# Two-layer encoder with mLSTM, retention and latent-attention mixers and feed-forward blocks

A Trainium2 kernel in Tile, and a series of changes to it. Each change is traced through the code, then its result is given.

The kernel runs a two-layer encoder over 256 tokens of 2048 channels, with weights streamed in chunks that ScalarE and VectorE split into the F32R tiles `whi` and `wlo`. The main line (`nat`, `stat`, `ff_tile`, `product`) issues TensorE matmuls into PSUM banks of the pools `pm` and `pside`. Smaller pieces are generators in the list `side`, which `pump` steps by an estimated clock and `finish` forces to run. `make_xT` transposes `x` into `xbuf` through one of two `views` that start eight elements apart, and `token_scale` makes the reciprocal norms `rs` and their row copy. The framework derives semaphore waits from the traced accesses and hands out the slots of each tag.

## The inputs

The reference program's inputs, by name, type and shape:

~~~text
x: float32 [1, 256, 2048]
positions: int32 [1, 256]
g_mix: float32 [2, 2048]
w_in: float32 [2, 2048, 4432]
b_gates: float32 [2, 16]
w_conv: float32 [2, 3, 1024]
g_ml_out: float32 [2, 512]
g_ret_out: float32 [2, 512]
g_q_norm: float32 [2, 512]
w_q_up: float32 [2, 512, 1536]
g_kv_norm: float32 [2, 256]
w_kv_up: float32 [2, 256, 2048]
w_out: float32 [2, 2048, 2048]
g_ffn: float32 [2, 2048]
w_ff1: float32 [2, 2048, 8192]
w_ff2: float32 [2, 8192, 2048]
g_final: float32 [2048]
~~~

## The kernel

This version passes the check below. Parts that the changes do not touch are left out, as marked.

~~~python
import math
from contextlib import ExitStack
import numpy as np
import concourse.bass as bass
import concourse.tile as tile
from concourse import mybir
from concourse._compat import with_exitstack
F32 = mybir.dt.float32
F32R = mybir.dt.float32r
I32 = mybir.dt.int32
AF = mybir.ActivationFunctionType
ALU = mybir.AluOpType
AX = mybir.AxisListType
PSUM = bass.MemoryType.PSUM
P = 128
S = 256
D = 2048
DEPTH = 2
KT = D // P
IN_W = 4432
FF = 4 * D
NGRP = 8
CH = 1024
EPS = 1e-6
NEG = -1e30
ML_SCALE = 128 ** -0.5
MLA_SCALE = 192 ** -0.5
NRAW = 4
NHL = 4
C_MASK = 0
C_DEC = 256
C_SC = 768
C_FREQ = 784
C_W = 816
G_MIX, G_FFN, G_ML, G_RET, G_Q, G_KV, W_CONV, B_GATE, PAR_W = 0, 16, 32, 36, 40, 44, 46, 70, 86
SEVEN = (("b11", "b12"), (), ("b22",), (), (), ("b21",), ())
def seven(g, i, c):
    loads = []
    for name in SEVEN[i]:
        r, col = int(name[1]) - 1, int(name[2]) - 1
        loads.append((name, ([g * 8 + 4 * c + r, g * 8 + 4 * c + 2 + r], 512 * col, 512)))
    return {"prod": i, "half": c, "loads": loads}
def chunk_loads(chunk):
    return chunk["loads"] if isinstance(chunk, dict) else [("ring", chunk)]
def weight_plan():
    plan = []
    def nat(key, l, mat, kts, c0, w):
        per = max(1, CH // w)
        if not plan:
            kts0, kts = kts[:2], kts[2:]
            chunks = [([k], c0, w) for k in kts0]
        else:
            chunks = []
        chunks += [(kts[i:i + per], c0, w) for i in range(0, len(kts), per)]
        plan.append((key, l, mat, chunks))
    def stat(key, l, mat, kts, tiles):
        per = CH // P
        pairs = [(t, k) for t in tiles for k in kts]
        chunks = [pairs[i:i + per] for i in range(0, len(pairs), per)]
        plan.append((key, l, mat, chunks))
# ... lines 61 to 84 left out
        def ff1(f):
            stat(("ff1", f), l, "w_ff1", k16, [f])
# ... lines 87 to 100 left out
def chunk_width(chunk):
    if isinstance(chunk, tuple):
        return len(chunk[0]) * chunk[2]
    return len(chunk) * P
def in_columns():
    r = np.arange
    return np.concatenate([
        r(0, 1024), r(3600, 4112), r(4112, 4432), r(2048, 2064), r(2064, 2576),
        r(1024, 1536), r(2576, 3088), r(1536, 2048), r(3088, 3600)])
def q_up_columns():
    c = np.arange(1536).reshape(8, 192)
    return np.concatenate([c[:, :128].reshape(-1), c[:, 128:].reshape(-1)])
def kv_up_columns():
    c = np.arange(2048).reshape(8, 256)
    return np.concatenate([c[:, :128].reshape(-1), c[:, 128:].reshape(-1)])
# ... lines 116 to 166 left out
        def cols(name):
            return np.asarray(inputs[name])[l].reshape(-1, P).T
# ... lines 169 to 179 left out
class Stream:
# ... lines 181 to 193 left out
    def load(self, upto):
        while self.nload < min(upto, len(self.loads)):
            i = self.nload
            name, f = self.loads[i][0], self.sizes[i]
            if name in self.halves:
                if self.halves[name] == 2:
                    if name in self.held:
                        return
                    self.held[name] = self.big.tile([P, 2, CH], F32, name="s" + name,
# ... lines 203 to 206 left out
            else:
                if self.ring == self.used + NRAW:
                    return
                t = self.pool.tile([P, CH], F32, name=f"wraw{i}", tag="wraw", bufs=NRAW)
# ... lines 211 to 215 left out
    def source(self, i):
# ... lines 217 to 226 left out
        if p == 0:
            if h == 0:
                held["u"] = self.big.tile([P, 2, CH], F32, name="su", tag="big3")
# ... lines 230 to 234 left out
        elif p == 5:
            V.tensor_tensor(held["u"][:, h, :], held["u"][:, h, :], last, op=ALU.add)
        if last is not None:
            self.used += 1
            return last
        src = held[{1: "u", 2: "u", 3: "b22", 4: "b12", 6: "u"}[p]][:, h, :]
        if p == 4 and h == 1:
            del held["b12"], held["b22"]
        return src
    def prep(self, upto):
        while self.nprep < min(upto, len(self.items)):
            i = self.nprep
            raw = self.source(i)
            f = raw.shape[-1]
            hi = self.pool.tile([P, CH], F32R, name=f"whi{i}", tag="whi", bufs=NHL)
            lo = self.pool.tile([P, CH], F32R, name=f"wlo{i}", tag="wlo", bufs=NHL)
            self.nc.scalar.activation(hi[:, :f], raw, AF.Copy)
            self.nc.vector.tensor_tensor(lo[:, :f], raw, hi[:, :f].bitcast(F32), op=ALU.subtract)
            self.parts[i] = (hi, lo)
            self.nprep += 1
            self.load(self.upto[i] + NRAW)
    def get(self, i):
        self.prep(i + NHL - 1)
        self.parts.pop(i - 1, None)
        return self.parts[i]
@with_exitstack
def encoder_kernel(ctx: ExitStack, tc: tile.TileContext, xin, posin, w, par, const, gfin, out, dump=None):
    nc = tc.nc
    plan = weight_plan()
    one = ctx.enter_context(tc.tile_pool(name="one", bufs=1))
    wp = ctx.enter_context(tc.tile_pool(name="wp", bufs=4))
    ap = ctx.enter_context(tc.tile_pool(name="ap", bufs=1))
    sp = ctx.enter_context(tc.tile_pool(name="sp", bufs=2))
    pm = ctx.enter_context(tc.tile_pool(name="pm", bufs=4, space=PSUM))
    pside = ctx.enter_context(tc.tile_pool(name="pside", bufs=4, space=PSUM))
    dp = ctx.enter_context(tc.tile_pool(name="dp", bufs=2, space=bass.MemoryType.DRAM))
    ctx.enter_context(tc.manual_schedule())
    V, A, T = nc.vector, nc.scalar, nc.tensor
    ws = Stream(nc, wp, ap, w, plan)
    cst = one.tile([P, C_W], F32, name="cst")
    head = one.tile([P, P + DEPTH * PAR_W], F32, name="head")
    xx = one.tile([P, 2, D], F32, name="xx")
    x = [xx[:, t, :] for t in range(2)]
    xbuf = one.tile([P, KT * 2 * S + 16], F32R, name="xT")
    views = [xbuf[:, o:o + KT * 2 * S].rearrange("p (k a s) -> p k a s", k=KT, a=2) for o in (0, 8)]
    view = [0]
    pos = one.tile([P, 2], I32, name="pos")
    ss = one.tile([P, 2, 4], F32, name="ss")
    rs = one.tile([P, 2], F32, name="rs")
    one.tile([P, 24], F32, name="pad")
    cosf = one.tile([P, 2, 64], F32, name="cosf")
    sinf = one.tile([P, 2, 64], F32, name="sinf")
    krl = one.tile([P, S], F32R, name="krl")
    ident = head[:, :P]
    prm = head[:, P:].rearrange("p (l c) -> p l c", l=DEPTH)
    nc.sync.dma_start(out=head, in_=par)
    c0 = 0
    for i, cw in enumerate((256, 256, 512, 512, 512)):
        nc.sync.dma_start(out=xx[:, :, c0:c0 + cw],
                          in_=xin[:, c0:c0 + cw].rearrange("(t p) c -> p t c", p=P))
        c0 += cw
        ws.load(i + 1)
    nc.sync.dma_start(out=pos, in_=posin)
    nc.sync.dma_start(out=cst, in_=const)
    nc.gpsimd.memset(krl.bitcast(F32), 0.0)
    warm = sp.tile([P, 512], mybir.dt.bfloat16, name="warm", tag="junk", bufs=1)
    V.memset(warm, 0.0)
    wps = pm.tile([P, 512], F32, name="wps", tag="m")
    for _ in range(8):
        T.matmul(wps, lhsT=warm[:, :P], rhs=warm, start=True, stop=True)
    def bank(name):
        return pside.tile([P, 512], F32, name=name, tag="s")
    def sumsq(src, acc, width):
        junk = sp.tile([P, 512], mybir.dt.bfloat16, name="junk", tag="junk", bufs=1)
        A.activation(junk[:, :width], src, AF.Square, accum_out=acc)
    def rsqrt(dst, src, n, scale):
        nt = sp.tile([P, 3, n], F32, name="nt", tag=f"nt{n}", bufs=2 if n == 2 else 1)
        v, y, a = nt[:, 0, :], nt[:, 1, :], nt[:, 2, :]
        iv = a.bitcast(I32)
        V.tensor_scalar(v, src, scale, EPS, op0=ALU.mult, op1=ALU.add)
        V.tensor_scalar(iv, v.bitcast(I32), 1, None, op0=ALU.arith_shift_right)
        V.tensor_scalar(y.bitcast(I32), iv, -1.0, float(0x5f3759df), op0=ALU.mult, op1=ALU.add)
        for it in range(3):
            yield 1.0
            V.tensor_tensor(a, y, y, op=ALU.mult)
            V.scalar_tensor_tensor(a, a, -0.5, v, op0=ALU.mult, op1=ALU.mult)
            V.scalar_tensor_tensor(dst if it == 2 else y, a, 1.5, y, op0=ALU.add, op1=ALU.mult)
    def split(*items):
        for hi, lo, src, *g in items:
            A.activation(hi, src, AF.Copy, **({"scale": g[0]} if g else {}))
        for hi, lo, src, *g in items:
            if g:
                V.scalar_tensor_tensor(lo, src, g[0], hi.bitcast(F32), op0=ALU.mult, op1=ALU.subtract)
            else:
                V.tensor_tensor(lo, src, hi.bitcast(F32), op=ALU.subtract)
    def tr(dst, src, n=P):
        T.transpose(dst, src, ident[:n, :n])
    def mm(ps, lhsT, rhs, start=True, stop=True):
        T.matmul(ps, lhsT=lhsT, rhs=rhs, start=start, stop=stop)
    side = []
    now = [0.0]
    class Task:
        def __init__(self, gen, after, delay):
            self.gen, self.after, self.delay = gen, after, delay
            self.n, self.done, self.ready = 0, False, None
        def free(self):
            for d in self.after:
                d, n = d if isinstance(d, tuple) else (d, 1 << 30)
                if not d.done and d.n < n:
                    return False
            if self.ready is None:
                self.ready = now[0] + self.delay
            return True
        def step(self):
            try:
                w = next(self.gen)
                self.n += 1
                self.ready = now[0] + (1.0 if w is None else w)
            except StopIteration:
                self.done = True
                side.remove(self)
        def finish(self, n=1 << 30):
            for d in self.after:
                d, m = d if isinstance(d, tuple) else (d, 1 << 30)
                d.finish(m)
            while not self.done and self.n < n:
                self.step()
    def add(gen, after=(), delay=0.0):
        t = Task(gen, list(after), delay)
        side.append(t)
        return t
    def pump(us, most=2):
        now[0] += us
        for t in list(side):
            if most and t.free() and t.ready <= now[0]:
                t.step()
                most -= 1
    def finish(t):
        t.finish()
    chunk_no = [0]
    def nat_steps(chunks, ps, lh, ll, base, first, last):
        n = sum(len(c[0]) for c in chunks)
        j = 0
        for kts, _, cw in chunks:
            hi, lo = ws.get(chunk_no[0])
            for i, k in enumerate(kts):
                whi, wlo = hi[:, i * cw:(i + 1) * cw], lo[:, i * cw:(i + 1) * cw]
                st, en = first and j == 0, last and j == n - 1
                ha, la = lh(k), ll(k)
                for t in range(2):
                    tk = slice(t * P, (t + 1) * P)
                    mm(ps[t][:, :cw], ha[:, tk], whi, st, False)
                    mm(ps[t][:, :cw], ha[:, tk], wlo, False, False)
                    mm(ps[t][:, :cw], la[:, tk], whi, False, en)
                j += 1
                pump(6 * cw / 2400)
            chunk_no[0] += 1
    def nat(chunks, lh, ll, evac):
        ps = [pm.tile([P, 512], F32, name="pm", tag="m") for _ in range(2)]
        nat_steps(chunks, ps, lh, ll, 0, True, True)
        evac(ps)
    def stat(chunks, kts, rh, rl, dst):
        for c in chunks:
            hi, lo = ws.get(chunk_no[0])
            for i, (t, k) in enumerate(c):
                whi, wlo = hi[:, i * P:(i + 1) * P], lo[:, i * P:(i + 1) * P]
                o = dst(t)
                ha, la = rh(k), rl(k)
                mm(o, whi, ha, k == kts[0], False)
                mm(o, whi, la, False, False)
                mm(o, wlo, ha, False, k == kts[-1])
                if i % 4 == 3:
                    pump(12 * 256 / 2400)
            chunk_no[0] += 1
    xt_task = {}
    def xboth(k):
        if k // 4 in xt_task:
            xt_task[k // 4].finish(1 + k % 4 // 2)
        return views[view[0]][:, k, :, :]
    def xh(k):
        return xboth(k)[:, 0, :]
    def xl(k):
        return xboth(k)[:, 1, :]
    def make_xT(b, g0, l, wait):
        xT = views[1 if g0 == G_FFN else 0]
        for pr in range(2):
            ps = bank("xt")
            for j in range(2):
                k = 4 * b + 2 * pr + j
                for t in range(2):
                    tr(ps[:, j * S + t * P:j * S + (t + 1) * P], x[t][:, k * P:(k + 1) * P])
            k = 4 * b + 2 * pr
            split(*[(xT[:, k + j, 0, :], xT[:, k + j, 1, :], ps[:, j * S:(j + 1) * S],
                     prm[:, l, g0 + k + j:g0 + k + j + 1]) for j in range(2)])
            yield 0.8 if pr == 0 else wait
        for t in range(2):
            sumsq(x[t][:, b * 512:(b + 1) * 512], ss[:, t, b:b + 1], 512)
    def token_scale():
        tot = sp.tile([P, 2], F32, name="tot", tag="tot")
        V.tensor_reduce(tot, ss, axis=AX.X, op=ALU.add)
        yield from rsqrt(rs, tot, 2, 1.0 / D)
        yield 1.0
        rsb = sp.tile([P, 2, P], F32, name="rsb", tag="rsb", bufs=1)
        ps = bank("rsb")
        for t in range(2):
            tr(ps[:, t * P:(t + 1) * P], rs[:, t:t + 1].broadcast_to([P, P]))
        V.tensor_copy(hflat(rsb), ps[:, :S])
        scale_rows.append(rsb)
    def new_xT(b, g0, l, wait=0.8):
        xt_task[b] = add(make_xT(b, g0, l, wait), [(xt_task[b - 1], 2)] if b else [])
        if b == 3:
            xt_last[:] = [add(token_scale(), xt_task.values(), 1.2)]
    xt_last = []
    scale_rows = []
    def rope_tables():
        TWO_PI = 2 * math.pi
        pf = sp.tile([P, 2], F32, name="pf", tag="sqf", bufs=1)
        ang = sp.tile([P, 2, 32], F32, name="ang", tag="pT", bufs=1)
        kk = ap.tile([P, 2, 32], F32, name="kk", tag="kr")
        kh = sp.tile([P, 2, 32], F32, name="kh", tag="rp1", bufs=1)
        V.tensor_copy(pf, pos)
        freq = cst[:, C_FREQ:C_FREQ + 32]
        for t in range(2):
            V.tensor_scalar(ang[:, t, :], freq, pf[:, t:t + 1], None, op0=ALU.mult)
        magic = 1.5 * 2 ** 23
        yield 2.4
        V.tensor_scalar(kk, ang, 1.0 / TWO_PI, magic, op0=ALU.mult, op1=ALU.add)
        V.tensor_scalar(kk, kk, magic, None, op0=ALU.subtract)
        V.tensor_scalar(kh, kk, 1.0 / 2048, magic, op0=ALU.mult, op1=ALU.add)
        V.tensor_scalar(kh, kh, magic, 2048.0, op0=ALU.subtract, op1=ALU.mult)
        V.tensor_tensor(kk, kk, kh, op=ALU.subtract)
        yield
        rem = TWO_PI
        parts = []
        for _ in range(4):
            m, e = math.frexp(rem)
            q = math.ldexp(math.floor(m * 2 ** 11) / 2 ** 11, e)
            parts.append(q)
            rem -= q
        for q in parts:
            yield 2.4
            V.scalar_tensor_tensor(ang, kh, -q, ang, op0=ALU.mult, op1=ALU.add)
            V.scalar_tensor_tensor(ang, kk, -q, ang, op0=ALU.mult, op1=ALU.add)
        V.tensor_scalar(ang, ang, 3.1415925, -3.1415925, op0=ALU.min, op1=ALU.max)
        yield
        A.activation(sinf[:, :, 0:32], ang, AF.Sin)
        A.activation(kk, ang, AF.Sin, scale=0.5)
        V.tensor_scalar(sinf[:, :, 32:64], sinf[:, :, 0:32], -1.0, None, op0=ALU.mult)
        V.tensor_tensor(kk, kk, kk, op=ALU.mult)
        for i in range(2):
            V.tensor_scalar(cosf[:, :, i * 32:(i + 1) * 32], kk, -2.0, 1.0, op0=ALU.mult, op1=ALU.add)
        yield
    def rope(dst, src, t, n):
        t1 = sp.tile([P, 512], F32, name="rp1", tag="rp1", bufs=1)[:, :n * 64]
        t2 = ap.tile([P, 512], F32, name="rp2", tag="sgx")[:, :n * 64]
        c = cosf[:, t, :].unsqueeze(1).broadcast_to([P, n, 64])
        s = sinf[:, t, :].unsqueeze(1).broadcast_to([P, n, 64])
        r3 = lambda a: a.rearrange("p (h c) -> p h c", c=64)
        dst = dst if len(dst.shape) == 3 else r3(dst)
        V.tensor_tensor(r3(t1), r3(src), c, op=ALU.mult)
        V.tensor_tensor(r3(t2), r3(src), s, op=ALU.mult)
# ... lines 496 to 498 left out
        V.tensor_tensor(d4[:, :, 1, :], a4[:, :, 1, :], b4[:, :, 0, :], op=ALU.add)
    def hflat(tl):
        return tl.rearrange("p a b -> p (a b)")
    def layer(l):
        g = prm[:, l, :]
        L = {}
        view[0] = 0
        def ev_cq(ps):
            L["cq"] = ap.tile([P, 2, 512], F32, name="cq", tag="nat", bufs=2)
            L["sq"] = sp.tile([P, 2, 2], F32, name="sq", tag="sq", bufs=1)
            for t in range(2):
                A.activation(L["cq"][:, t, :], ps[t], AF.Copy, scale=rs[:, t:t + 1])
                sumsq(L["cq"][:, t, :], L["sq"][:, 0, t:t + 1], 512)
        def cq_task():
            cq = L["cq"]
            L["chi"] = ap.tile([P, 6, S], F32R, name="chi", tag="hhi", bufs=2)
            L["clo"] = ap.tile([P, 6, S], F32R, name="clo", tag="hlo", bufs=2)
            r = sp.tile([P, 2], F32, name="rcq", tag="rcq", bufs=1)
# ... lines 517 to 520 left out
            for pr in range(2):
                ps = bank("cqt")
                for j in range(2):
                    k = 2 * pr + j
                    for t in range(2):
                        tr(ps[:, j * S + t * P:j * S + (t + 1) * P], cq[:, t, k * P:(k + 1) * P])
                split(*[(L["chi"][:, k, :], L["clo"][:, k, :], ps[:, (k % 2) * S:(k % 2 + 1) * S],
                         g[:, G_Q + k:G_Q + k + 1]) for k in (2 * pr, 2 * pr + 1)])
                yield 1.5
        def ev_ckv(ps):
            L["ckv"] = ap.tile([P, 2, 512], F32, name="ckv", tag="nat", bufs=2)
            L["gt"] = sp.tile([P, 2, 16], F32, name="gt", tag="gt", bufs=1)
            for t in range(2):
                A.activation(L["ckv"][:, t, :320], ps[t][:, :320], AF.Copy, scale=rs[:, t:t + 1])
                V.scalar_tensor_tensor(L["gt"][:, t, :], ps[t][:, 320:336], rs[:, t:t + 1],
                                       g[:, B_GATE:B_GATE + 16], op0=ALU.mult, op1=ALU.add)
                sumsq(L["ckv"][:, t, :256], L["sq"][:, 1, t:t + 1], 256)
        def ckv_task():
            ckv = L["ckv"]
            r = sp.tile([P, 2], F32, name="rckv", tag="rckv", bufs=1)
# ... lines 541 to 551 left out
            kr = ap.tile([P, 2, P], F32, name="kr", tag="kr")
            krh = L["krh"] = ap.tile([P, S], F32R, name="krh", tag="krh")
# ... lines 554 to 562 left out
        def qr_task():
            qr = L["qr"]
            qd = ap.tile([P, 2, 8, 2, 64], F32, name="qd", tag="hlo", bufs=2)
# ... lines 566 to 570 left out
            qrT = L["qrT"] = ap.tile([P, 8, S], F32R, name="qrT", tag="hhi", bufs=2)
# ... lines 572 to 581 left out
        def mla_head(h):
            qT, kT, qrT, krh, v = L["qT"], L["kT"], L["qrT"], L["krh"], L["v"]
            if h == 0:
                L["y1"] = (ap.tile([P, 8, S], F32R, name="yhi1", tag="hhi", bufs=2),
                           ap.tile([P, 8, S], F32R, name="ylo1", tag="hlo", bufs=2))
# ... lines 587 to 594 left out
            mx = sp.tile([P, 4], F32, name="mx", tag="mx")
            sm = sp.tile([P, 4], F32, name="sm", tag="sm")
# ... lines 597 to 599 left out
            pr = sp.tile([P, 2, S], F32, name="pr", tag="pr")
# ... lines 601 to 612 left out
            pT = sp.tile([P, 2, S], F32, name="pT", tag="pT", bufs=1)
# ... lines 614 to 619 left out
        def gate_task():
# ... lines 621 to 627 left out
            R = lambda n, w, tag: ap.tile([4, w], F32, name=n, tag=tag)
# ... lines 629 to 647 left out
            def seg(tl, d, ch):
                a = tl[:, d * S + ch * P:d * S + (ch + 1) * P]
                return a if d == 0 else a[:, ::-1]
# ... lines 651 to 662 left out
            sc = sp.tile([4, 4], F32, name="gsc", tag="gsc", bufs=1)
# ... lines 664 to 676 left out
            L["Mx"] = dp.tile([4, 512], F32, name="mx_rows")
# ... lines 678 to 680 left out
            yield 3.7
            ps = bank("gcol")
            for i in range(4):
                tr(ps[:, 4 * i:4 * i + 4], c[:, i * P:(i + 1) * P], 4)
                tr(ps[:, 16 + 4 * i:20 + 4 * i], ene[:, i * P:(i + 1) * P], 4)
            for d in range(2):
                tr(ps[:, 32 + 4 * d:36 + 4 * d], wend[:, d * P:(d + 1) * P], 4)
            L["col"] = sp.tile([P, 40], F32, name="col", tag="col", bufs=1)
            V.tensor_copy(L["col"], ps[:, :40])
        def ev_qk(i, pr, ps):
            if "mt" not in L:
                L["mt"] = ap.tile([P, 2, 4, S], F32, name="mt", tag="hlo", bufs=2)
            V.tensor_tensor(L["mt"][:, i, 2 * pr:2 * pr + 2, :], ps.rearrange("p (a b) -> p a b", a=2),
                            hflat(scale_rows[-1]).unsqueeze(1).broadcast_to([P, 2, S]), op=ALU.mult)
        def conv_task(i):
            xt = L["mt"][:, i]
            o = ap.tile([P, 4, S], F32, name="mqk", tag=f"mqk{i}")
# ... lines 698 to 707 left out
            for j in range(2):
                sg = ap.tile([P, 512], F32, name="sg", tag="sgx")
                o2 = hflat(o[:, 2 * j:2 * j + 2, :])
                A.activation(sg, o2, AF.Sigmoid)
                yield 1.2
                V.scalar_tensor_tensor(o2, o2, ML_SCALE if i == 0 else 1.0, sg, op0=ALU.mult, op1=ALU.mult)
        def ev_mlv(ps):
            finish(gat)
            v = ap.tile([P, 1088], F32, name="mlv", tag="mlv")[:, :1032].rearrange("p (a b c) -> p a b c", a=2, b=4)
            L["mlv"] = v
            nc.gpsimd.memset(v[:, :, :, 128:129].rearrange("p a b c -> p (a b c)"), 1.0)
            for t in range(2):
                A.activation(v[:, t, :, 0:128], ps[t].rearrange("p (h c) -> p h c", h=4), AF.Copy,
                             scale=rs[:, t:t + 1])
        def ml_head(h):
            qT, kT, v, col, mx = L["mT", 0], L["mT", 1], L["mlv"], L["col"], L["Mx"]
            if "hy" not in L:
                L["hy"] = ap.tile([P, 2, 2, 4, P], F32, name="hy", tag="big1")
                L["hs"] = sp.tile([P, 2, 4], F32, name="hs", tag="hs", bufs=1)
            hb, hs = L["hy"][:, 0], L["hs"]
            wt = sp.tile([P, 768], F32, name="wt", tag="pr")
            nc.scalar.dma_start(out=wt[:, :512], in_=mx[h:h + 1, :].broadcast_to([P, 512]))
            yield 4.0
            for i, j, d in ((4, 2, 1), (5, 1, 0), (0, 0, 0), (3, 3, 1)):
# ... lines 732 to 736 left out
            yield 1.2
            ps = bank("st")
            for t in range(2):
                mm(ps[:, t * S:(t + 1) * S], kT[:, h, t * P:(t + 1) * P], qT[:, h, :], True, True)
            yield 1.2
            V.tensor_tensor(wt[:, :512], wt[:, :512], ps, op=ALU.mult)
# ... lines 743 to 746 left out
            for d, terms in enumerate((((0, 0, 0), (1, 0, 1), (1, 1, 5)), ((0, 0, 4), (0, 1, 2), (1, 1, 3)))):
                pn.append(bank("num"))
                for j, (l_, s_, i) in enumerate(terms):
                    mm(pn[d][:, l_ * 129:(l_ + 1) * 129], wt[:, i * P:(i + 1) * P], v[:, s_, h, :],
                       j == 0 or terms[j - 1][0] != l_, j == 2 or terms[j + 1][0] != l_)
                yield 1.2
            dn = sp.tile([P, 8], F32, name="dn", tag="dn")
# ... lines 754 to 766 left out
        def ev_gate(name, silu):
            def ev(ps):
                o = ap.tile([P, 2, 512], F32, name=name, tag="nat", bufs=2)
                L[name] = o
                for t in range(2):
                    A.activation(o[:, t, :], ps[t], AF.Sigmoid, scale=rs[:, t:t + 1])
                    if silu:
                        V.scalar_tensor_tensor(o[:, t, :], ps[t], rs[:, t:t + 1], o[:, t, :],
                                               op0=ALU.mult, op1=ALU.mult)
            return ev
        def y0():
            if "y0" not in L:
                L["y0"] = (ap.tile([P, 8, S], F32R, name="yhi0", tag="hhi", bufs=2),
                           ap.tile([P, 8, S], F32R, name="ylo0", tag="hlo", bufs=2))
            return L["y0"]
        def head_out(src, stat_, gate, k0, g0):
            yhi, ylo = y0()
            r = sp.tile([P, 2, 4], F32, name="hr", tag="hr", bufs=1)
# ... lines 785 to 800 left out
        def ev_rqk(ps):
            L["rqk"] = ap.tile([P, 2, 512], F32, name="rqk", tag="rqk")
            for t in range(2):
                A.activation(L["rqk"][:, t, :], ps[t], AF.Copy, scale=rs[:, t:t + 1])
        def rqk_task():
            for t in range(2):
                rope(L["rqk"][:, t, :], L["rqk"][:, t, :], t, 8)
                yield 2.5
        def ev_rv(ps):
            L["rv"] = ap.tile([P, 2, 512], F32, name="rv", tag="rv")
            for t in range(2):
                A.activation(L["rv"][:, t, :], ps[t], AF.Copy, scale=rs[:, t:t + 1])
        def ret_task():
            rqk, v = L["rqk"], L["rv"]
            big = ap.tile([P, 3, 512], F32, name="rsc", tag="big3")
            sc, rT = big[:, 0:2, :], big[:, 2, :].rearrange("p (a b) -> p a b", a=2)
            qz = ap.tile([P, 2, 4, S], F32, name="rq", tag="big2")
# ... lines 818 to 839 left out
            R = ap.tile([P, 2, 2, P], F32, name="rR", tag="sgx")
# ... lines 841 to 853 left out
            L["ys"] = sp.tile([P, 2, 4], F32, name="ys", tag="ys", bufs=1)
        def ret_head(h):
# ... lines 856 to 861 left out
            sd = sp.tile([P, 2, P], F32, name="sd", tag="pT", bufs=1)
# ... lines 863 to 884 left out
        L["qT"] = ap.tile([P, 8, S], F32, name="qT", tag="big1")
        L["kT"] = ap.tile([P, 8, S], F32, name="kT", tag="big2")
        L["v"] = ap.tile([P, 2, 1024], F32, name="v", tag="big3")
        for h in range(0, 8, 4):
            ps = [pm.tile([P, 512], F32, name="pm", tag="m") for _ in range(2)]
# ... lines 890 to 894 left out
            def ev_v(ps):
                for t in range(2):
                    A.activation(L["v"][:, t, b * 512:(b + 1) * 512], ps[t], AF.Copy)
            nat(take(), chi(4), clo(4), ev_v)
        for h in range(0, 8, 2):
            ps = pm.tile([P, 512], F32, name="pm", tag="m")
            stat(take(), [0, 1, 2, 3], chi(0), clo(0), lambda t: ps[:, (t - h) * S:(t - h + 1) * S])
            A.activation(hflat(L["qT"][:, h:h + 2, :]), ps, AF.Copy)
        def ev_qr(ps):
            L["qr"] = ap.tile([P, 2, 512], F32, name="qr", tag="nat", bufs=2)
            for t in range(2):
                A.activation(L["qr"][:, t, :], ps[t], AF.Copy)
# ... lines 907 to 914 left out
        for i in range(2):
            chunks = take()
            pss = []
            for pr in range(2):
                ps = pm.tile([P, 512], F32, name="pm", tag="m")
                stat(chunks[4 * pr:4 * pr + 4], list(range(16)), xh, xl,
                     lambda t: ps[:, t % 2 * S:(t % 2 + 1) * S])
                pss.append(ps)
            finish(qrt)
            for pr in range(2):
                ev_qk(i, pr, pss[pr])
            cv.append(add(conv_task(i), [rqt, gat] + cv, 2.0))
        nat(take(), xh, xl, ev_mlv)
        mlh = []
        for h in range(4):
            dep = [cv[1], gat, heads[-1]] if h == 0 else [(mlh[-1], 3)] + [(t, 7) for t in mlh[-2:-1]]
            mlh.append(add(ml_head(h), dep, 2.0))
        nat(take(), xh, xl, ev_rv)
        ret = add(ret_task(), [rqt, cv[1], heads[-1]], 2.0)
        reth = []
        for h in range(4):
            reth.append(add(ret_head(h), [ret, (mlh[0], 2)] + reth[-1:]))
        def ev_so(ps):
            ev_gate("so", False)(ps)
        nat(take(), xh, xl, ev_so)
        mlo = add(late(lambda: head_out(L["hy"][:, 0], L["hs"], L["so"], 0, G_ML)), [mlh[-1]], 2.0)
        nat(take(), xh, xl, ev_gate("sg_r", True))
        reto = add(late(lambda: head_out(L["hy"][:, 1], L["ys"], L["sg_r"], 4, G_RET)), [mlo, reth[-1]], 2.0)
        def yh(k):
            finish(heads[k - 8] if k >= 8 else mlo if k < 4 else reto)
            return (L["y0"] if k < 8 else L["y1"])[0][:, k % 8, :]
        def yl(k):
            return (L["y0"] if k < 8 else L["y1"])[1][:, k % 8, :]
        def ev_x(b):
            def ev(ps):
                xs = slice(b * 512, (b + 1) * 512)
                for t in range(2):
                    V.tensor_tensor(x[t][:, xs], ps[t], x[t][:, xs], op=ALU.add)
            return ev
        pss = [[pm.tile([P, 512], F32, name="pm", tag="m") for _ in range(2)] for _ in range(2)]
        for b in range(2):
            nat_steps(take(), pss[b], yh, yl, 0, True, False)
        for b in range(2):
            nat_steps(take(), pss[b], yh, yl, 0, False, True)
            ev_x(b)(pss[b])
            new_xT(b, G_FFN, l)
        for b in range(2, 4):
            nat(take(), yh, yl, ev_x(b))
            new_xT(b, G_FFN, l)
        view[0] = 1
        hts, qs, fs, evs = {}, {}, {}, {}
        def ff_evac(f, ps):
            gi, i = divmod(f, 8)
            if i == 0:
                hts[gi] = (ap.tile([P, 8, S], F32R, name="hhi", tag="hhi", bufs=2),
                           ap.tile([P, 8, S], F32R, name="hlo", tag="hlo", bufs=2))
            if i % 4 == 0:
                qs[gi, i // 4] = ap.tile([P, 4, S], F32, name="fq", tag="nat", bufs=2)
            hh, hl = hts[gi]
            q = qs[gi, i // 4][:, i % 4, :]
            r = sp.tile([P, S], F32, name="fr", tag="pr")
            u = sp.tile([P, S], F32, name="fu", tag="pT", bufs=1)
            A.activation(r, ps[:, S:], AF.Copy)
            V.tensor_tensor(r, ps[:, :S], r, op=ALU.add)
            yield 1.0
            if f == 0:
                finish(xt_last[-1])
            V.scalar_tensor_tensor(u, r, 0.0, hflat(scale_rows[-1]), op0=ALU.max, op1=ALU.mult)
            yield 1.0
            A.activation(q, u, AF.Square)
            yield 1.0
            split((hh[:, i, :], hl[:, i, :], q))
        def new_evac(f, ps):
            evs[f] = add(ff_evac(f, ps), [evs[f - 1]] if f else [])
        def ff_sums(gi, j):
            if j == 0:
                fs[gi] = [[ap.tile([P, 2, 4, P], F32R, name=f"s{n}{i}", tag=tag) for n, tag in (("hi", th), ("lo", tl))]
                          for i, (th, tl) in enumerate((("rqk", "rv"), ("mqk0", "mqk1")))]
            v = qs[gi, j].rearrange("p (a b) (t c) -> p a b t c", b=2, t=2)
            a11, a21, a12, a22 = v[:, :, 0, 0, :], v[:, :, 0, 1, :], v[:, :, 1, 0, :], v[:, :, 1, 1, :]
            s = ap.tile([P, 4, 2, P], F32, name="fsum", tag="g_eu")
            V.tensor_tensor(s[:, 0], a22, a21, op=ALU.subtract)
            V.scalar_tensor_tensor(s[:, 1], a11, -1.0, s[:, 0], op0=ALU.mult, op1=ALU.subtract)
            yield 1.2
            V.scalar_tensor_tensor(s[:, 2], s[:, 1], -1.0, a12, op0=ALU.mult, op1=ALU.subtract)
            V.tensor_tensor(s[:, 3], a11, a21, op=ALU.subtract)
            for i in range(2):
                yield 1.2
                hi, lo = (t[:, :, 2 * j:2 * j + 2, :] for t in fs[gi][i])
                split((hi, lo, s[:, 2 * i:2 * i + 2]))
        def ff_tile(ps, chunk, first, last):
            hi, lo = ws.get(chunk_no[0])
            for j, (_, k) in enumerate(chunk):
                whi, wlo = hi[:, j * P:(j + 1) * P], lo[:, j * P:(j + 1) * P]
                both = xboth(k)
                end = last and j == len(chunk) - 1
                if end:
                    mm(ps[:, :S], wlo, both[:, 0, :], False, False)
                mm(ps, whi, hflat(both), first and j == 0, end)
                if not end:
                    mm(ps[:, :S], wlo, both[:, 0, :], False, False)
                if j % 4 == 3:
                    pump(12 * 256 / 2400)
            chunk_no[0] += 1
        def ff1(f):
            ps = bank("f")
            for half, chunk in enumerate(take()):
                ff_tile(ps, chunk, half == 0, half == 1)
            new_evac(f, ps)
        pa = {}
        def product(gi, i):
            hh, hl = hts[gi]
            acc = i in (0, 2, 4, 6)
            if i in (0, 1):
                pa[i] = bank("pa" if i == 0 else "pd")
            elif i == 5:
                pa[1] = bank("pe")
            ps = pa[0 if acc else 1]
            raw = {0: (0, 0), 5: (1, 0), 6: (1, 1)}
            if i not in raw:
                a, j = {1: (0, 0), 2: (0, 1), 3: (1, 0), 4: (1, 1)}[i]
                if i == 1:
                    sums[gi, 1].finish()
                hi, lo = fs[gi][a]
            for c in take():
                whi, wlo = ws.get(chunk_no[0])
                for e in range(2):
# ... lines 1042 to 1048 left out
                    wh, wl = whi[:, e * 512:(e + 1) * 512], wlo[:, e * 512:(e + 1) * 512]
                    st = i in (0, 1, 5) and kp == 0
                    T.matmul(ps, lhsT=ha, rhs=wh, start=st, stop=False, skip_group_check=True)
                    T.matmul(ps, lhsT=ha, rhs=wl, start=False, stop=False, skip_group_check=True)
                    T.matmul(ps, lhsT=la, rhs=wh, start=False, stop=kp == 3, skip_group_check=True)
                    pump(3 * 512 / 2400)
                chunk_no[0] += 1
# ... lines 1056 to 1059 left out
                V.tensor_tensor(xs, xs, ps, op=op)
        def hk(gi, part):
            def get(k):
                evs[k].finish()
                return hts[gi][part][:, k % 8, :]
            return get
        ps = [bank("f") for i in range(2)]
        for half in range(2):
            for t in range(2):
                ff_tile(ps[t], take()[0], half == 0, half == 1)
                if half == 1:
                    new_evac(t, ps[t])
        sums = {}
        keep = []
        for f in range(2, 8):
            ff1(f)
            if f == 5:
                sums[0, 0] = add(ff_sums(0, 0), [evs[3]])
        sums[0, 1] = add(ff_sums(0, 1), [evs[7], sums[0, 0]])
        for gi in range(NGRP - 1):
            more = gi + 1 < NGRP - 1
            for i in range(8):
                ff1((gi + 1) * 8 + i)
                if i < 7:
                    product(gi, i)
                if not keep:
                    keep += [[pm.tile([P, 512], F32, name="pk", tag="m") for _ in range(2)] for _ in range(2)]
                nat_steps(take(), keep[i // 4], hk(gi, 0), hk(gi, 1), 0, gi == 0 and i % 4 == 0,
                          i == 7 and not more and l == DEPTH - 1)
                if more and i == 5:
                    sums[gi + 1, 0] = add(ff_sums(gi + 1, 0), [evs[(gi + 1) * 8 + 3]])
            if more:
                sums[gi + 1, 1] = add(ff_sums(gi + 1, 1), [evs[(gi + 1) * 8 + 7], sums[gi + 1, 0]])
        if l == DEPTH - 1:
            ev_x(3)(keep[1])
        gi = NGRP - 1
        lh, ll = hk(gi, 0), hk(gi, 1)
        for b in range(4):
            if l == DEPTH - 1 and b == 3:
                last_block(take(), lh, ll)
                return
            ps = keep[b - 2] if b >= 2 else [bank("pb") for t in range(2)]
            nat_steps(take(), ps, lh, ll, 0, b < 2, True)
            ev_x(b)(ps)
            if l + 1 < DEPTH:
                new_xT(b, G_MIX, l + 1)
            else:
                add(final_part(b))
    def late(f):
        yield from f()
    fin = {}
    def final_part(b):
        if b == 0:
            fin["g"] = ap.tile([P, D], F32, name="gf", tag="big1")
            nc.scalar.dma_start(out=fin["g"], in_=gfin)
        xs = slice(b * 512, (b + 1) * 512)
        yield 2.0
        for t in range(2):
            sumsq(x[t][:, xs], ss[:, t, b:b + 1], 512)
        yield 4.0
        for t in range(2):
            V.tensor_tensor(x[t][:, xs], x[t][:, xs], fin["g"][:, xs], op=ALU.mult)
    def last_block(chunks, lh, ll):
        parts = []
        for c in chunks:
            hi, lo = ws.get(chunk_no[0])
            chunk_no[0] += 1
            parts += [(k, hi[:, i * 512:(i + 1) * 512], lo[:, i * 512:(i + 1) * 512]) for i, k in enumerate(c[0])]
        sq = sp.tile([P, 2, 5], F32, name="sqf", tag="sqf", bufs=1)
        for t in range(2):
            tot, v, root = sq[:, t, 2:3], sq[:, t, 3:4], sq[:, t, 4:5]
            tk = slice(t * P, (t + 1) * P)
            for hf in range(2):
                cs = slice(hf * 256, hf * 256 + 256)
                xs = slice(1536 + hf * 256, 1792 + hf * 256)
                ps = pm.tile([P, 512], F32, name="pm", tag="m")[:, :256]
                for k, whi, wlo in parts:
                    st, en = k == parts[0][0], k == parts[-1][0]
                    mm(ps, lh(k)[:, tk], whi[:, cs], st, False)
                    mm(ps, lh(k)[:, tk], wlo[:, cs], False, False)
                    mm(ps, ll(k)[:, tk], whi[:, cs], False, en)
                    pump(3 * 256 / 2400)
                V.tensor_tensor(x[t][:, xs], ps, x[t][:, xs], op=ALU.add)
                sumsq(x[t][:, xs], sq[:, t, hf:hf + 1], 256)
                if hf == 0:
                    while side:
                        side[0].finish()
                else:
                    V.tensor_reduce(tot, ss[:, t, 0:3], axis=AX.X, op=ALU.add)
                    V.tensor_tensor(tot, tot, sq[:, t, 0:1], op=ALU.add)
                    V.tensor_scalar(tot, tot, 1.0 / D, EPS, op0=ALU.mult, op1=ALU.add)
                    A.activation(root, sq[:, t, 1:2], AF.Sqrt, scale=1.0 / D, bias=tot)
                    V.scalar_tensor_tensor(v, sq[:, t, 1:2], 1.0 / D, tot, op0=ALU.mult, op1=ALU.add)
            r = rs[:, t:t + 1]
            V.reciprocal(r, root)
            V.tensor_tensor(tot, r, r, op=ALU.mult)
            V.scalar_tensor_tensor(tot, tot, -0.5, v, op0=ALU.mult, op1=ALU.mult)
            V.scalar_tensor_tensor(r, tot, 1.5, r, op0=ALU.add, op1=ALU.mult)
            tok = slice(t * P, (t + 1) * P)
            for i, b in enumerate((1, 0, 3, 2)):
                xs = x[t][:, b * 512:(b + 1) * 512]
                if b == 1:
                    V.tensor_scalar(xs, xs, r, None, op0=ALU.mult)
                elif b == 3:
                    V.scalar_tensor_tensor(xs, xs, r, fin["g"][:, 1536:], op0=ALU.mult, op1=ALU.mult)
                else:
                    A.activation(xs, xs, AF.Copy, scale=r)
                nc.sync.dma_start(out=out[tok, b * 512:(b + 1) * 512], in_=xs)
    for b in range(4):
        new_xT(b, G_MIX, 0, 5.0)
    ws.prep(1)
    xt_task[0].finish(1)
    tables = [add(rope_tables(), [xt_task[3]])]
    for l in range(DEPTH):
        layer(l)
def device_arrays(inputs):
    return {
        "x": np.ascontiguousarray(np.asarray(inputs["x"]).reshape(S, D)),
        "pos": np.ascontiguousarray(np.asarray(inputs["positions"]).reshape(2, P).T),
        "w": lay_out_weights(inputs),
        "par": lay_out_params(inputs),
        "const": constants(),
        "gfin": np.ascontiguousarray(np.broadcast_to(np.asarray(inputs["g_final"])[None, :], (P, D))),
    }
def kernel(**inputs):
    import concourse.bacc as _bacc
    from concourse.bass_utils import run_bass_kernel_spmd as _run
    nc = _bacc.Bacc("TRN2", target_bir_lowering=False, num_devices=1)
    arrays, args = {}, []
    for name, a in device_arrays(inputs).items():
        arrays[f"in_{name}_dram"] = a
        args.append(nc.dram_tensor(f"in_{name}_dram", a.shape, mybir.dt.from_np(a.dtype),
                                   kind="ExternalInput").ap())
    args.append(nc.dram_tensor("out_0_dram", (S, D), F32, kind="ExternalOutput").ap())
# ... lines 1194 to 1198 left out
~~~

## The check

Each version is built for the chip and then run in the instruction-level simulator with its race detector on. The run must end, and the outputs must be finite and agree with the reference within bounds. A version can fail by a data race (a PSUM bank conflict among them), a semaphore race, a deadlock, NaN or inf, wrong values, a read of memory that it has not written, or a refusal by the build. The simulator fills memory that was never written with NaN and refuses most reads of bytes that still belong to an earlier tile. Tile gives a tile its slot at its first write; tiles of one tag take their slots in the order in which the code first writes them, while other ready work may be reordered; a deadlock over slots is found when the kernel is built.

## Change 1, to the kernel above

~~~diff
--- before.py
+++ after.py
@@ -713,9 +713,9 @@
                 V.scalar_tensor_tensor(o2, o2, ML_SCALE if i == 0 else 1.0, sg, op0=ALU.mult, op1=ALU.mult)
         def ev_mlv(ps):
             finish(gat)
-            v = ap.tile([P, 1088], F32, name="mlv", tag="mlv")[:, :1032].rearrange("p (a b c) -> p a b c", a=2, b=4)
+            v = ap.tile([P, 2, 4, 129], F32, name="mlv", tag="mlv")
             L["mlv"] = v
-            nc.gpsimd.memset(v[:, :, :, 128:129].rearrange("p a b c -> p (a b c)"), 1.0)
+            V.memset(v[:, :, :, 128:129].rearrange("p a b c -> p (a b c)"), 1.0)
             for t in range(2):
                 A.activation(v[:, t, :, 0:128], ps[t].rearrange("p (h c) -> p h c", h=4), AF.Copy,
                              scale=rs[:, t:t + 1])
@@ -957,11 +957,10 @@
         for b in range(2):
             nat_steps(take(), pss[b], yh, yl, 0, False, True)
             ev_x(b)(pss[b])
-            new_xT(b, G_FFN, l)
+            new_xT(b, G_FFN, l, True)
         for b in range(2, 4):
             nat(take(), yh, yl, ev_x(b))
-            new_xT(b, G_FFN, l)
-        view[0] = 1
+            new_xT(b, G_FFN, l, True)
         hts, qs, fs, evs = {}, {}, {}, {}
         def ff_evac(f, ps):
             gi, i = divmod(f, 8)
~~~

This gives the `mlv` tile its exact four-dimensional shape, moves its memset from `nc.gpsimd` to `V`, passes `True` as a fourth argument to `new_xT` for `G_FFN`, and drops `view[0] = 1`. Two things are to be checked: whether `True` is a valid value for the `wait` that `make_xT` yields, and whether `xboth` in the feed-forward part reads the entry of `views` that `make_xT` wrote.

The fourth parameter of `new_xT` is `wait`, so `make_xT` runs `yield 0.8 if pr == 0 else wait` with `True`. `step` adds the yielded value to `now[0]`, and `True` adds as 1, so the task is ready 1 µs later instead of 0.8 µs. That is valid and only moves the timing. The `mlv` tile keeps its 2 x 4 x 129 = 1032 columns, and `V` writes the same ones.

`views` starts its two entries at elements 0 and 8 of `xbuf`. For `G_FFN`, `make_xT` picks `views[1 if g0 == G_FFN else 0]`, so block `k` is written from element 512k + 8. `xboth` reads `views[view[0]]`. `layer` sets `view[0] = 0` and the line that raised it to 1 is gone, so `ff_tile` reads block `k` from element 512k.

Column s of a high half therefore holds token s - 8. Its first eight columns hold low parts of the previous block or, for `k` 0, elements left from `G_MIX`. Every `ff1` in both layers multiplies displaced tokens, which gives finite but wrong values.

Verdict: it gives wrong values.

Result: the version gave wrong values.

~~~text
output 0 (1, 256, 2048): relative error 1.129e+00 (under 2e-2 is asked for); farthest at (0, 255, 115): -94.65855407714844 for 41.28800964355469
~~~

## Change 2, to the kernel above

~~~diff
--- before.py
+++ after.py
@@ -502,7 +502,6 @@
     def layer(l):
         g = prm[:, l, :]
         L = {}
-        view[0] = 0
         def ev_cq(ps):
             L["cq"] = ap.tile([P, 2, 512], F32, name="cq", tag="nat", bufs=2)
             L["sq"] = sp.tile([P, 2, 2], F32, name="sq", tag="sq", bufs=1)
@@ -715,7 +714,7 @@
             finish(gat)
             v = ap.tile([P, 1088], F32, name="mlv", tag="mlv")[:, :1032].rearrange("p (a b c) -> p a b c", a=2, b=4)
             L["mlv"] = v
-            nc.gpsimd.memset(v[:, :, :, 128:129].rearrange("p a b c -> p (a b c)"), 1.0)
+            V.memset(v[:, :, :, 128:129].rearrange("p a b c -> p (a b c)"), 1.0)
             for t in range(2):
                 A.activation(v[:, t, :, 0:128], ps[t].rearrange("p (h c) -> p h c", h=4), AF.Copy,
                              scale=rs[:, t:t + 1])
~~~

This removes `view[0] = 0` from the start of `layer` and issues the memset of the last column of `mlv` from `V` instead of `nc.gpsimd`. Two things are to be checked: whether in every layer `xboth` reads the entry of `views` that `make_xT` filled for `G_MIX`, and whether the ones in `mlv` are written before the matmuls of `ml_head` read them.

`view` begins as `[0]`, so the mixing part of layer 0 reads `views[0]`. `view[0] = 1` then runs ahead of the feed-forward part, and with the reset gone it is still 1 when `layer(1)` starts. Layer 0 ends with `new_xT(b, G_MIX, l + 1)`, for which `make_xT` picks `views[1 if g0 == G_FFN else 0]`, entry 0. Block `k` is written from element 512k of `xbuf`, while `xh` and `xl` read it from 512k + 8.

In layer 1 column s of a high half is thus token s + 8, and its last eight columns are low parts of tokens 0 to 7. For `k` 15 the low half ends in elements 8192 to 8199, left by the `G_FFN` pass of layer 0.

`V.memset` in `ev_mlv` fills the same eight columns and is traced before `ml_head` is added, so the framework makes the matmuls on `v[:, s_, h, :]` wait for it. That place holds. The shifted operands make layer 1, and with it the output, wrong.

Verdict: it gives wrong values.

Result: the version gave wrong values.

~~~text
output 0 (1, 256, 2048): relative error 5.076e-01 (under 2e-2 is asked for); farthest at (0, 245, 853): 94.17298126220703 for 32.40632247924805
~~~

## Change 3, to the kernel above

~~~diff
--- before.py
+++ after.py
@@ -273,15 +273,13 @@
     ws = Stream(nc, wp, ap, w, plan)
     cst = one.tile([P, C_W], F32, name="cst")
     head = one.tile([P, P + DEPTH * PAR_W], F32, name="head")
-    xx = one.tile([P, 2, D], F32, name="xx")
-    x = [xx[:, t, :] for t in range(2)]
-    xbuf = one.tile([P, KT * 2 * S + 16], F32R, name="xT")
-    views = [xbuf[:, o:o + KT * 2 * S].rearrange("p (k a s) -> p k a s", k=KT, a=2) for o in (0, 8)]
-    view = [0]
     pos = one.tile([P, 2], I32, name="pos")
     ss = one.tile([P, 2, 4], F32, name="ss")
     rs = one.tile([P, 2], F32, name="rs")
-    one.tile([P, 24], F32, name="pad")
+    one.tile([P, 40], F32, name="pad")
+    xx = one.tile([P, 2, D], F32, name="xx")
+    x = [xx[:, t, :] for t in range(2)]
+    xT = one.tile([P, KT, 2, S], F32R, name="xT")
     cosf = one.tile([P, 2, 64], F32, name="cosf")
     sinf = one.tile([P, 2, 64], F32, name="sinf")
     krl = one.tile([P, S], F32R, name="krl")
@@ -410,13 +408,12 @@
     def xboth(k):
         if k // 4 in xt_task:
             xt_task[k // 4].finish(1 + k % 4 // 2)
-        return views[view[0]][:, k, :, :]
+        return xT[:, k, :, :]
     def xh(k):
         return xboth(k)[:, 0, :]
     def xl(k):
         return xboth(k)[:, 1, :]
     def make_xT(b, g0, l, wait):
-        xT = views[1 if g0 == G_FFN else 0]
         for pr in range(2):
             ps = bank("xt")
             for j in range(2):
@@ -429,21 +426,30 @@
             yield 0.8 if pr == 0 else wait
         for t in range(2):
             sumsq(x[t][:, b * 512:(b + 1) * 512], ss[:, t, b:b + 1], 512)
-    def token_scale():
+    def token_scale(rows_by_pe):
         tot = sp.tile([P, 2], F32, name="tot", tag="tot")
         V.tensor_reduce(tot, ss, axis=AX.X, op=ALU.add)
         yield from rsqrt(rs, tot, 2, 1.0 / D)
-        yield 1.0
+        if rows_by_pe:
+            yield 1.0
+            rsb = sp.tile([P, 2, P], F32, name="rsf", tag="rsb", bufs=1)
+            ps = bank("rsf")
+            for t in range(2):
+                tr(ps[:, t * P:(t + 1) * P], rs[:, t:t + 1].broadcast_to([P, P]))
+            V.tensor_copy(hflat(rsb), ps[:, :S])
+            scale_rows.append(rsb)
+            return
+        rows = dp.tile([2, P], F32, name="rs_rows")
         rsb = sp.tile([P, 2, P], F32, name="rsb", tag="rsb", bufs=1)
-        ps = bank("rsb")
-        for t in range(2):
-            tr(ps[:, t * P:(t + 1) * P], rs[:, t:t + 1].broadcast_to([P, P]))
-        V.tensor_copy(hflat(rsb), ps[:, :S])
         scale_rows.append(rsb)
-    def new_xT(b, g0, l, wait=0.8):
+        yield 2.4
+        nc.scalar.dma_start(out=rows.rearrange("t p -> p t"), in_=rs)
+        yield 8.0
+        nc.scalar.dma_start(out=rsb, in_=rows.unsqueeze(0).broadcast_to([P, 2, P]))
+    def new_xT(b, g0, l, rows_by_pe, wait=0.8):
         xt_task[b] = add(make_xT(b, g0, l, wait), [(xt_task[b - 1], 2)] if b else [])
         if b == 3:
-            xt_last[:] = [add(token_scale(), xt_task.values(), 1.2)]
+            xt_last[:] = [add(token_scale(rows_by_pe), xt_task.values(), 1.2)]
     xt_last = []
     scale_rows = []
     def rope_tables():
@@ -502,7 +508,6 @@
     def layer(l):
         g = prm[:, l, :]
         L = {}
-        view[0] = 0
         def ev_cq(ps):
             L["cq"] = ap.tile([P, 2, 512], F32, name="cq", tag="nat", bufs=2)
             L["sq"] = sp.tile([P, 2, 2], F32, name="sq", tag="sq", bufs=1)
@@ -715,7 +720,7 @@
             finish(gat)
             v = ap.tile([P, 1088], F32, name="mlv", tag="mlv")[:, :1032].rearrange("p (a b c) -> p a b c", a=2, b=4)
             L["mlv"] = v
-            nc.gpsimd.memset(v[:, :, :, 128:129].rearrange("p a b c -> p (a b c)"), 1.0)
+            V.memset(v[:, :, :, 128:129].rearrange("p a b c -> p (a b c)"), 1.0)
             for t in range(2):
                 A.activation(v[:, t, :, 0:128], ps[t].rearrange("p (h c) -> p h c", h=4), AF.Copy,
                              scale=rs[:, t:t + 1])
@@ -957,11 +962,10 @@
         for b in range(2):
             nat_steps(take(), pss[b], yh, yl, 0, False, True)
             ev_x(b)(pss[b])
-            new_xT(b, G_FFN, l)
+            new_xT(b, G_FFN, l, True)
         for b in range(2, 4):
             nat(take(), yh, yl, ev_x(b))
-            new_xT(b, G_FFN, l)
-        view[0] = 1
+            new_xT(b, G_FFN, l, True)
         hts, qs, fs, evs = {}, {}, {}, {}
         def ff_evac(f, ps):
             gi, i = divmod(f, 8)
@@ -1086,7 +1090,7 @@
                     keep += [[pm.tile([P, 512], F32, name="pk", tag="m") for _ in range(2)] for _ in range(2)]
                 nat_steps(take(), keep[i // 4], hk(gi, 0), hk(gi, 1), 0, gi == 0 and i % 4 == 0,
                           i == 7 and not more and l == DEPTH - 1)
-                if more and i == 5:
+                if more and i == 4:
                     sums[gi + 1, 0] = add(ff_sums(gi + 1, 0), [evs[(gi + 1) * 8 + 3]])
             if more:
                 sums[gi + 1, 1] = add(ff_sums(gi + 1, 1), [evs[(gi + 1) * 8 + 7], sums[gi + 1, 0]])
@@ -1102,7 +1106,7 @@
             nat_steps(take(), ps, lh, ll, 0, b < 2, True)
             ev_x(b)(ps)
             if l + 1 < DEPTH:
-                new_xT(b, G_MIX, l + 1)
+                new_xT(b, G_MIX, l + 1, False)
             else:
                 add(final_part(b))
     def late(f):
@@ -1166,7 +1170,7 @@
                     A.activation(xs, xs, AF.Copy, scale=r)
                 nc.sync.dma_start(out=out[tok, b * 512:(b + 1) * 512], in_=xs)
     for b in range(4):
-        new_xT(b, G_MIX, 0, 5.0)
+        new_xT(b, G_MIX, 0, False, 5.0)
     ws.prep(1)
     xt_task[0].finish(1)
     tables = [add(rope_tables(), [xt_task[3]])]
~~~

This replaces the two `views` by one `xT`, reorders tiles in `one`, sends the `G_MIX` scale rows through DRAM, moves a memset to `V`, and queues `ff_sums` at `i == 4`. Two things are to be checked: whether every read of `scale_rows[-1]` follows the DMA that fills `rsb`, and whether `product` has finished with `fs[gi]` before `ff_sums` rewrites its slots.

`ev_qk` reads the `rsb` of `G_MIX`. `token_scale` appends it in its fourth step, the one that completes `rs`, and issues the two DMAs after waits of 2.4 and 8.0 µs. `ev_cq` scales by `rs`, which the passing kernel above, with the same first four steps, must have complete by then, so that step is traced before the q projection. From there the four q `stat` calls pump 8 times and the two over 16 `k` pump 16 times, at 1.28 µs: 30.7 µs before the first `ev_qk`. `token_scale` stands in `side` ahead of the layer's own tasks. The accesses to `rows` and `rsb` give the framework the completion waits that the Trainium skill's DMA page demands even on one queue. For `G_FFN` the append follows the copy, and `ff_evac` calls `finish(xt_last[-1])` at f 0.

`product` reads `fs[gi]` only for i 1 to 4, since `raw` covers 0, 5 and 6. At i 4 `product(gi, 4)` is traced before `ff_sums(gi + 1, 0)` is added, so the writes into `rqk`, `rv`, `mqk0` and `mqk1` wait for the matmuls of `product` that read those slots. `evs[(gi + 1) * 8 + 3]` exists since i 3. One `xT` serves writers and readers.

Verdict: it passes the check.

Result: the version passed the check.

## Change 4, on top of change 3

This one passes the check and is taken as given; some later changes start from it.

~~~diff
--- before.py
+++ after.py
@@ -266,7 +266,7 @@
     ap = ctx.enter_context(tc.tile_pool(name="ap", bufs=1))
     sp = ctx.enter_context(tc.tile_pool(name="sp", bufs=2))
     pm = ctx.enter_context(tc.tile_pool(name="pm", bufs=4, space=PSUM))
-    pside = ctx.enter_context(tc.tile_pool(name="pside", bufs=4, space=PSUM))
+    pside = ctx.enter_context(tc.tile_pool(name="pside", bufs=1, space=PSUM))
     dp = ctx.enter_context(tc.tile_pool(name="dp", bufs=2, space=bass.MemoryType.DRAM))
     ctx.enter_context(tc.manual_schedule())
     V, A, T = nc.vector, nc.scalar, nc.tensor
@@ -274,14 +274,13 @@
     cst = one.tile([P, C_W], F32, name="cst")
     head = one.tile([P, P + DEPTH * PAR_W], F32, name="head")
     pos = one.tile([P, 2], I32, name="pos")
-    ss = one.tile([P, 2, 4], F32, name="ss")
-    rs = one.tile([P, 2], F32, name="rs")
-    one.tile([P, 40], F32, name="pad")
     xx = one.tile([P, 2, D], F32, name="xx")
     x = [xx[:, t, :] for t in range(2)]
     xT = one.tile([P, KT, 2, S], F32R, name="xT")
     cosf = one.tile([P, 2, 64], F32, name="cosf")
     sinf = one.tile([P, 2, 64], F32, name="sinf")
+    ss = one.tile([P, 2, 4], F32, name="ss")
+    rs = one.tile([P, 2], F32, name="rs")
     krl = one.tile([P, S], F32R, name="krl")
     ident = head[:, :P]
     prm = head[:, P:].rearrange("p (l c) -> p l c", l=DEPTH)
@@ -300,8 +299,12 @@
     wps = pm.tile([P, 512], F32, name="wps", tag="m")
     for _ in range(8):
         T.matmul(wps, lhsT=warm[:, :P], rhs=warm, start=True, stop=True)
-    def bank(name):
-        return pside.tile([P, 512], F32, name=name, tag="s")
+    turn = [0, (0, 1, 2, 3)]
+    def bank(name, i=None):
+        if i is None:
+            i = turn[1][turn[0] % len(turn[1])]
+            turn[0] += 1
+        return pside.tile([P, 512], F32, name=name, tag=f"s{i}")
     def sumsq(src, acc, width):
         junk = sp.tile([P, 512], mybir.dt.bfloat16, name="junk", tag="junk", bufs=1)
         A.activation(junk[:, :width], src, AF.Square, accum_out=acc)
@@ -454,7 +457,7 @@
     scale_rows = []
     def rope_tables():
         TWO_PI = 2 * math.pi
-        pf = sp.tile([P, 2], F32, name="pf", tag="sqf", bufs=1)
+        pf = sp.tile([P, 2], F32, name="pf", tag="pf", bufs=1)
         ang = sp.tile([P, 2, 32], F32, name="ang", tag="pT", bufs=1)
         kk = ap.tile([P, 2, 32], F32, name="kk", tag="kr")
         kh = sp.tile([P, 2, 32], F32, name="kh", tag="rp1", bufs=1)
@@ -718,7 +721,7 @@
                 V.scalar_tensor_tensor(o2, o2, ML_SCALE if i == 0 else 1.0, sg, op0=ALU.mult, op1=ALU.mult)
         def ev_mlv(ps):
             finish(gat)
-            v = ap.tile([P, 1088], F32, name="mlv", tag="mlv")[:, :1032].rearrange("p (a b c) -> p a b c", a=2, b=4)
+            v = ap.tile([P, 2, 4, 129], F32, name="mlv", tag="mlv")
             L["mlv"] = v
             V.memset(v[:, :, :, 128:129].rearrange("p a b c -> p (a b c)"), 1.0)
             for t in range(2):
@@ -1021,7 +1024,7 @@
                     pump(12 * 256 / 2400)
             chunk_no[0] += 1
         def ff1(f):
-            ps = bank("f")
+            ps = bank("f", f % 2)
             for half, chunk in enumerate(take()):
                 ff_tile(ps, chunk, half == 0, half == 1)
             new_evac(f, ps)
@@ -1030,9 +1033,9 @@
             hh, hl = hts[gi]
             acc = i in (0, 2, 4, 6)
             if i in (0, 1):
-                pa[i] = bank("pa" if i == 0 else "pd")
+                pa[i] = bank("pa" if i == 0 else "pd", 2 + i)
             elif i == 5:
-                pa[1] = bank("pe")
+                pa[1] = bank("pe", 3)
             ps = pa[0 if acc else 1]
             raw = {0: (0, 0), 5: (1, 0), 6: (1, 1)}
             if i not in raw:
@@ -1067,12 +1070,14 @@
                 evs[k].finish()
                 return hts[gi][part][:, k % 8, :]
             return get
-        ps = [bank("f") for i in range(2)]
+        turn[1] = (2, 3)
+        ps = [bank("f", i) for i in range(2)]
         for half in range(2):
             for t in range(2):
                 ff_tile(ps[t], take()[0], half == 0, half == 1)
                 if half == 1:
                     new_evac(t, ps[t])
+        turn[1] = (0, 1)
         sums = {}
         keep = []
         for f in range(2, 8):
@@ -1102,9 +1107,10 @@
             if l == DEPTH - 1 and b == 3:
                 last_block(take(), lh, ll)
                 return
-            ps = keep[b - 2] if b >= 2 else [bank("pb") for t in range(2)]
+            ps = keep[b - 2] if b >= 2 else [bank("pb", 2 * (1 - b) + t) for t in range(2)]
             nat_steps(take(), ps, lh, ll, 0, b < 2, True)
             ev_x(b)(ps)
+            turn[1] = (2, 3) if b == 0 else (0, 1, 2, 3)
             if l + 1 < DEPTH:
                 new_xT(b, G_MIX, l + 1, False)
             else:
~~~

## Change 5, on top of change 4

~~~diff
--- before.py
+++ after.py
@@ -1033,9 +1033,9 @@
             hh, hl = hts[gi]
             acc = i in (0, 2, 4, 6)
             if i in (0, 1):
-                pa[i] = bank("pa" if i == 0 else "pd", 2 + i)
+                pa[i] = bank("pa" if i == 0 else "pd")
             elif i == 5:
-                pa[1] = bank("pe", 3)
+                pa[1] = bank("pe")
             ps = pa[0 if acc else 1]
             raw = {0: (0, 0), 5: (1, 0), 6: (1, 1)}
             if i not in raw:
@@ -1070,8 +1070,7 @@
                 evs[k].finish()
                 return hts[gi][part][:, k % 8, :]
             return get
-        turn[1] = (2, 3)
-        ps = [bank("f", i) for i in range(2)]
+        ps = [bank("f") for i in range(2)]
         for half in range(2):
             for t in range(2):
                 ff_tile(ps[t], take()[0], half == 0, half == 1)
~~~

This lets `pa`, `pd`, `pe` and the first two `f` tiles take their tags from the rotation in `turn`, and removes the assignment `turn[1] = (2, 3)` before them. Two things are to be checked: whether the first two `f` tiles and the `rsf` tile can all obtain slots, and whether `ff1` never needs the tag that `pa` holds while its sums run across `product` calls.

The rotation covers four tags when the first two `f` tiles take theirs. The two `xt` tiles of `xt_task[3]` take the next two, and `rsf` comes round to the tag of f 0. The loop pumps eight times. `new_evac(0, ...)` follows pump 6, `ff_evac(0)` reads both halves of its tile at pump 7, and `rsf` is requested at pump 8, so all these tiles obtain slots.

After the loop `turn[1] = (0, 1)`, so `pa` lands on `s1` or `s0`, each with one buffer. `product` accumulates into it at i 0, 2, 4 and 6, so its slot is held until `product(0, 6)`. `ff1((gi + 1) * 8 + i)` stands before `product(gi, i)` and takes tag `f % 2`. With `pa` on `s1`, `ff1(9)` needs that slot at i 1; with `pa` on `s0`, `ff1(10)` needs it at i 2.

That first matmul waits for `pa`. The release of `pa` needs later `product` matmuls, which stand behind it on TensorE under `tc.manual_schedule()`. The four `whi` slots fill behind it, and nothing moves.

Verdict: it deadlocks.

Result: the version deadlocked.

~~~text
DeadlockException: Deadlock detected!
Tile f_4159 (needed by I-4164, InstMatmult from kernel.py::334) is waiting for a slot of tag 's1' of pool 'pside' (bufs=1); all of that tag's slots are held by pa_4094.
Tile whi138_4201 (needed by I-4203, InstActivation from kernel.py::251) is waiting for a slot of tag 'whi' of pool 'wp' (bufs=4); all of that tag's slots are held by whi134_4116, whi135_4136, whi136_4160, whi137_4180.
Tile wraw144_4234 (needed by I-4235, InstDMACopy from kernel.py::213) is waiting for a slot of tag 'wraw' of pool 'wp' (bufs=4); all of that tag's slots are held by wraw138_4070, wraw139_4099, wraw140_4120, wraw143_4220.
If the tiles on a line above must be live at the same time, raise bufs= for their tag or give some of them another tag.
  line 1203, in kernel: with tile.TileContext(nc) as tc:
~~~

## Change 6, on top of change 4

~~~diff
--- before.py
+++ after.py
@@ -1099,8 +1099,6 @@
                     sums[gi + 1, 0] = add(ff_sums(gi + 1, 0), [evs[(gi + 1) * 8 + 3]])
             if more:
                 sums[gi + 1, 1] = add(ff_sums(gi + 1, 1), [evs[(gi + 1) * 8 + 7], sums[gi + 1, 0]])
-        if l == DEPTH - 1:
-            ev_x(3)(keep[1])
         gi = NGRP - 1
         lh, ll = hk(gi, 0), hk(gi, 1)
         for b in range(4):
~~~

This removes the last layer's call `ev_x(3)(keep[1])`, which stood between the loop over groups and the loop over the four output blocks. Two things are to be checked: whether the partial sums gathered in `keep[1]` reach the last 512 columns of `x` in the last layer, and whether the `pm` tiles of `last_block` find slots of tag `m` that are free.

`keep[1]` collects `nat_steps` at i 4 to 7 for gi 0 to 6, that is 56 of the 64 `k` tiles, for columns 1536 to 2047. In layer 0 the line `ps = keep[b - 2] if b >= 2` hands it to `ev_x(3)`. In the last layer b 3 calls `last_block` and returns before that line. `last_block` opens fresh `pm` tiles with `st` at `parts[0][0]`, multiplies only group 7 through `lh` and `ll`, and adds only that `ps` to `x`. With the removed call, nothing brings `keep[1]` into `x`. The last 512 columns lack seven eighths of their feed-forward sum, and their squares enter `root`, so `r` mis-scales all 2048 columns.

Tag `m` has four buffers, all held by `keep`. The last access to `keep[1]` is now its closing matmul at gi 6, i 7, which frees two slots, and `ev_x(2)` reads `keep[0]` before `last_block`. Each tile of `last_block` is read by its own add. The slots suffice, so the version runs to its end with finite but wrong values.

Verdict: it gives wrong values.

Result: the version gave wrong values.

~~~text
output 0 (1, 256, 2048): relative error 2.913e-01 (under 2e-2 is asked for); farthest at (0, 173, 2019): 17.94076919555664 for -47.84917068481445
~~~

## Change 7, to the kernel above

~~~diff
--- before.py
+++ after.py
@@ -502,7 +502,6 @@
     def layer(l):
         g = prm[:, l, :]
         L = {}
-        view[0] = 0
         def ev_cq(ps):
             L["cq"] = ap.tile([P, 2, 512], F32, name="cq", tag="nat", bufs=2)
             L["sq"] = sp.tile([P, 2, 2], F32, name="sq", tag="sq", bufs=1)
@@ -713,9 +712,9 @@
                 V.scalar_tensor_tensor(o2, o2, ML_SCALE if i == 0 else 1.0, sg, op0=ALU.mult, op1=ALU.mult)
         def ev_mlv(ps):
             finish(gat)
-            v = ap.tile([P, 1088], F32, name="mlv", tag="mlv")[:, :1032].rearrange("p (a b c) -> p a b c", a=2, b=4)
+            v = ap.tile([P, 2, 4, 129], F32, name="mlv", tag="mlv")
             L["mlv"] = v
-            nc.gpsimd.memset(v[:, :, :, 128:129].rearrange("p a b c -> p (a b c)"), 1.0)
+            V.memset(v[:, :, :, 128:129].rearrange("p a b c -> p (a b c)"), 1.0)
             for t in range(2):
                 A.activation(v[:, t, :, 0:128], ps[t].rearrange("p (h c) -> p h c", h=4), AF.Copy,
                              scale=rs[:, t:t + 1])
~~~

This removes `view[0] = 0` from the start of `layer`, declares the `mlv` tile as `[P, 2, 4, 129]` instead of slicing a wider one, and issues its memset from `V`. Two things are to be checked: whether the `mlv` tile gives `ml_head` the same values and ones column, and whether `xboth` in each layer reads the entry of `views` that `make_xT` wrote for `G_MIX`.

The new `mlv` tile has 2 x 4 x 129 = 1032 columns per partition with strides 516, 129 and 1, the layout that the slice `[:, :1032]` gave after its rearrange. The memset addresses the same eight columns, and `ev_mlv` issues it from `V` before `ml_head` is added, so the framework orders it ahead of the matmuls on `v[:, s_, h, :]`. `ml_head` gets the same values and ones.

`xboth` indexes `views[view[0]]`, whose entries start at elements 0 and 8 of `xbuf`. `view` starts at 0, and layer 0 executes `view[0] = 1` ahead of its feed-forward part. With the reset removed, `layer(1)` begins with 1. Its operand was written by `new_xT(b, G_MIX, l + 1)`, and `make_xT` uses entry 0 for `G_MIX`, so block `k` lies at 512k while `xh` and `xl` read from 512k + 8.

Each high half then delivers token s + 8 in column s and ends with low parts of tokens 0 to 7. The evacuations still scale by `rs` of token s. Layer 1 mixes displaced tokens, and the output is finite but wrong.

Verdict: it gives wrong values.

Result: the version gave wrong values.

~~~text
output 0 (1, 256, 2048): relative error 5.076e-01 (under 2e-2 is asked for); farthest at (0, 245, 853): 94.17298126220703 for 32.406925201416016
~~~
